# A change to a kernel

A Trainium2 kernel in raw Bass. Each change is traced through the code before it is run; then its result is given, and at the end why.

## The inputs

From the reference program:

~~~python
D_MODEL = 1024
BATCH = 1
SEQ = 512
DEPTH = 1
CHUNK = 64
QBLK = 128
ATT_HEADS = 16
ATT_HEAD_DIM = 64
ATT_WIDTH = ATT_HEADS * ATT_HEAD_DIM
POOL_WINDOWS = (2, 4, 8, 16)
POOL_GROUPS = len(POOL_WINDOWS)
POOL_WIDTH = D_MODEL
POOL_GROUP_DIM = POOL_WIDTH // POOL_GROUPS
SSM_EXPAND = 2
SSM_INNER = SSM_EXPAND * D_MODEL
SSM_HEAD_DIM = 64
SSM_HEADS = SSM_INNER // SSM_HEAD_DIM
SSM_GROUPS = 4
SSM_HEADS_PER_GROUP = SSM_HEADS // SSM_GROUPS
SSM_STATE = 128
SSM_CONV = 4
SSM_CONV_DIM = SSM_INNER + 2 * SSM_GROUPS * SSM_STATE
N_BRANCHES = 3
N_EXPERTS = 16
N_EXPERT_GROUPS = 4
EXPERTS_PER_GROUP = N_EXPERTS // N_EXPERT_GROUPS
TOP_K = 2
EXPERT_DFF = 512
MOE_BLOCK = 256
DEEPNORM_ALPHA = (2 * DEPTH) ** 0.25
DEEPNORM_BETA = (8 * DEPTH) ** -0.25
LN_EPS = 1e-5
RMS_EPS = 1e-6
IN_SPLITS = (ATT_WIDTH, ATT_WIDTH, ATT_WIDTH, ATT_HEADS, POOL_WIDTH,
             SSM_INNER, SSM_CONV_DIM, SSM_HEADS, N_BRANCHES * D_MODEL)
IN_WIDTH = sum(IN_SPLITS)
DEPTH_2 = 2
def setup_inputs(seed=0):
    out = dict(first_inputs(seed))
    for name, value in second_inputs(seed + 1).items():
        if name != "x":
            out[name + "_2"] = value
    return out
def setup_inputs(seed=0):
    import zlib
    import numpy as np
    out = dict(_drawn_inputs(seed))
    spreads = {}
    factors = {'b_forget': 44.68,
     'pool_scale': 3.384,
     'conv_b': 8.0,
     'd_skip': 6.687,
     'ssm_norm_w': 3.836,
     'b_ada': 2.943,
     'ln_ffn_b': 2.697,
     'mla_q_norm_2': 8.0,
     'mla_kv_norm_2': 8.0,
     'ssm_log_dt_2': 61.976,
     'ssm_a_re_2': 64.0,
     'ssm_a_im_2': 55.736,
     'ssm_b_re_2': 64.0,
     'ssm_b_im_2': 64.0,
     'ssm_c_re_2': 64.0,
     'ssm_c_im_2': 64.0,
     'ssm_b_glu_2': 64.0,
     'mlp_b1_2': 8.0,
     'mlp_b2_2': 6.092,
     'mod_mix_b_2': 8.0,
     'mod_ffn_b_2': 5.072,
     'ln_mix_b_2': 3.735,
     'ln_ffn_b_2': 3.889}
    for name, (base, spread) in spreads.items():
        noise = np.random.default_rng([zlib.crc32(name.encode()), seed]).standard_normal(out[name].shape)
        drawn = base * np.exp(spread * noise) if base else spread * noise
        out[name] = __import__('jax').numpy.asarray(drawn.astype(out[name].dtype))
    for name, factor in factors.items():
        out[name] = (out[name] * factor).astype(out[name].dtype)
    return out
~~~

## The kernel

This version passes the check below. Parts that the changes do not touch are left out, as marked.

~~~python
from contextlib import ExitStack, contextmanager
import math
import concourse.bass as bass
from concourse import mybir
F32 = mybir.dt.float32
I32 = mybir.dt.int32
F32R = mybir.dt.float32r
ALU = mybir.AluOpType
ACT = mybir.ActivationFunctionType
AX = mybir.AxisListType
P = 128
D = 1024
KD = D // P
T = 512
TB = T // P
STRIP = 512
FT = STRIP // P
HALF = STRIP // 2
HT = HALF // P
HEADS, HD = 16, 64
# ... lines 21 to 28 left out
U0 = F0 + HEADS
# ... lines 30 to 38 left out
NE, EG, DFF = 16, 4, 512
KE = DFF // P
# ... lines 41 to 47 left out
GC, STATE = 16, 64
# ... lines 49 to 73 left out
    for name, rows in VECTORS:
# ... lines 75 to 104 left out
        self.ps = stack.enter_context(nc.psum_tensor("banks", [P, 8, 512], F32))
    def sb(self, name, shape, dt=F32, stack=None):
        row = 4 * math.prod(shape[1:])
        return (stack or self.stack).enter_context(self.nc.sbuf_tensor(name, shape, dt, align_bytes=ALIGN if row >= ALIGN else 32))
# ... lines 109 to 121 left out
def constant_tiles(k):
    places, groups = vector_places()
    k.places = places
    k.ident = k.sb("ident", [P, P])
    k.ones = k.sb("ones", [P, P])
    k.future_mask = k.sb("future_mask", [P, P])
    k.past_cap = k.sb("past_cap", [P, P])
    k.cols = k.sb("cols", [P, groups * P])
    k.eps_ln = k.sb("eps_ln", [P, 1])
    k.eps_rms = k.sb("eps_rms", [P, 1])
    k.silu_c = k.sb("silu_c", [P, 2, KD])
    k.mod = k.sb("mod", [P, 48 + 4 * 24])
    k.x = k.sb("x", [P, KD, T])
# ... lines 135 to 140 stand in the diff
    ps, places, w_in, w_ada = k.ps, k.places, k.ins["w_in"][0], k.ins["w_ada"][0]
    groups = vector_places()[1]
    rows_of = {"conv_w": "k (j p) -> (k j) p", "ssm_a_re_2": "(two j) s -> j two s", "ssm_a_im_2": "(two j) s -> j two s"}
    HK = KD // 2
    STRIPS, WHOLE = 4, 2
    ADDED = tuple(st for st in range(STRIPS) if st != WHOLE)
    QK, QS = 2, 4
    with k.stage("opening", "rows_zeroed", "first_rows", "rows_loaded", *(f"x_loaded{b}" for b in range(TB)), "pool_step", "consts_ready",
                 "first_turned", "params_turned", "params_copied", "block_turned", "x_copied", "summed", "mean_ready", "squared", "log_done",
                 "root_done", "scaled", "n_turned", "n_copied", "exp_done", "silu_step", "silu_done", *(f"strip{n}" for n in range(2 * STRIPS)),
                 "vec_step", "acc_done", "whole_done", "cols_summed", "mod_step", "forget_loaded", "w_high", "w_low", "h_act", "h_dve",
                 "h_high", "h_low", "products_done") as (block, s, sb):
        rows = sb("rows", [P, groups, P])
# ... lines 154 to 158 left out
        f_raw, f_parts = sb("f_raw", [P, KD, P]), sb("f_parts", [P, 2, KD, P], F32R)
# ... lines 160 to 181 left out
        def _(sp):
# ... lines 183 to 187 left out
            for n in range(2 * STRIPS):
                src = columns(w_ada[n % 2 * HK * P:(n % 2 + 1) * HK * P, :], n // 2 * STRIP)
                sp.dma_start(half_strip(n), src).then_inc(s[f"strip{n}"], 16)
# ... lines 191 to 195 left out
        def _(pool):
            pool.memset(rows[:], 0.0).then_inc(s["rows_zeroed"], 1)
            pool.memset(k.ident[:], 0.0).then_inc(s["pool_step"], 1)
            pool.memset(k.ones[:], 1.0).then_inc(s["pool_step"], 1)
            pool.memset(k.future_mask[:], 0.0).then_inc(s["pool_step"], 1)
# ... lines 201 to 204 left out
            pool.affine_select(out=k.ident[:], in_=k.ident[:], compare_op=ALU.not_equal, fill=1.0, base=0,
                               pattern=[[-1, P]], channel_multiplier=1).then_inc(s["consts_ready"], 1)
            pool.affine_select(out=k.future_mask[:], in_=k.future_mask[:], compare_op=ALU.is_ge, fill=NEG, base=0,
# ... lines 208 to 211 left out
        def _(pe):
            def turn_block(b):
                pe.wait_ge(s[f"x_loaded{b}"], 16)
                for c in range(KD):
                    mm = pe.transpose(ps[:, c, b * P:(b + 1) * P], xt[:, b, c * P:(c + 1) * P], k.ident[:])
                mm.then_inc(s["block_turned"], 1)
            def turn_tile(c):
# ... lines 219 to 222 left out
                for b in range(TB):
                    pe.wait_ge(s["scaled"], b + 1)
                    mm = pe.transpose(ps[:, c % 4, b * P:(b + 1) * P], xt[:, b, c * P:(c + 1) * P], k.ident[:])
# ... lines 226 to 236 left out
            def sum_strip(n):
                pe.wait_ge(s["acc_done"], n + 1)
                for f in range(FT):
                    mm = pe.matmul(ps[:, 6, FT * n + f:FT * n + f + 1], acc[:, n, f * P:(f + 1) * P], k.ones[:, 0:1], start=True, stop=True)
# ... lines 241 to 243 left out
            pe.transpose(ps[:, 7, 0:P], rows[:, 0, :], k.ident[:]).then_inc(s["first_turned"], 1)
# ... lines 245 to 255 left out
            for kk in range(KD):
                if kk == KD - 2:
                    pe.wait_ge(s["rows_loaded"], 16 * len(later_rows))
                    for g in range(1, groups):
                        mm = pe.transpose(ps[:, 1, (g - 1) * P:g * P], rows[:, g, :], k.ident[:])
# ... lines 261 to 268 left out
        def _(act):
            def exponent(j, name):
                at = places[name][0]
                act.activation(sig[:, j, :], k.cols[:, at:at + KD], ACT.Exp, scale=-1.0).then_inc(s["exp_done"], 1)
            def high(n):
                if n == 0:
                    act.wait_ge(s["forget_loaded"], 16)
                    act.activation(f_parts[:, 0], f_raw[:], ACT.Copy).then_inc(s["w_high"], 1)
# ... lines 277 to 321 left out
        def _(dve):
            step = Steps(dve, s["vec_step"])
            silu_step = Steps(dve, s["silu_step"])
            def silu(j, name):
                at = places[name][0]
                dve.wait_ge(s["exp_done"], j + 1)
# ... lines 328 to 354 left out
            def low(n):
                dve.wait_ge(s["w_high"], n + 1)
                raw, w = (f_raw[:], f_parts) if n == 0 else (k.qkv_raw[:, 0, n - 1], qkv[:, n - 1])
                dve.tensor_tensor(w[:, 1], raw, w[:, 0].bitcast(F32), ALU.subtract).then_inc(s["w_low"], 1)
# ... lines 359 to 382 left out
            for c in range(KD):
                dve.wait_ge(s["h_high"], c + 1)
                dve.tensor_tensor(k.hp[:, 1, c], q[:, c % QS, :], k.hp[:, 0, c].bitcast(F32), ALU.subtract).then_inc(s["h_low"], 1)
# ... lines 386 to 393 left out
def strip(k, slot, kt=KD):
# ... lines 395 to 397 left out
class Halves:
# ... lines 399 to 404 left out
        rows = lambda w, first: [columns(w[first:first + D, :], n * HALF, HALF) for n in range(o)]
# ... lines 406 to 426 left out
    def low(self, dve, n):
        dve.wait_ge(self.high_done, n + 1)
        dve.tensor_tensor(self.parts[:, n % 2, 1], raw_half(self.k, n), self.parts[:, n % 2, 0].bitcast(F32), ALU.subtract).then_inc(self.low_done, 1)
# ... lines 430 to 449 left out
class SplitProducts:
    SEMS = ("raw_loaded0", "raw_loaded1", "raw_loaded2", "raw_loaded3", "high_done", "low_done", "half_used", "x_high", "x_low")
    PRIMED = ("low_done", "half_used")
    def __init__(self, k, s, sb, parts=None):
# ... lines 454 to 458 left out
    def load(self, sp, n, src, base=0):
# ... lines 460 to 463 left out
        sp.dma_start(self.raw(n), src).then_inc(self.s[f"raw_loaded{n % 4}"], 16)
# ... lines 465 to 472 left out
    def low(self, dve, n, base=0):
        s = self.s
        dve.wait_ge(s["high_done"], base + n + 1)
        dve.tensor_tensor(self.parts[:, n % 2, 1], self.raw(n), self.parts[:, n % 2, 0].bitcast(F32),
                          ALU.subtract).then_inc(s["low_done"], 1)
# ... lines 478 to 488 left out
class SplitLinear(SplitProducts):
    HALVES = D // HALF
    def __init__(self, k, block, s, sb, w, x=None, then=None, x_parts=None, ahead=None, parts=None):
# ... lines 492 to 522 left out
    def vector(self, dve, epilogue=None):
        for kk in range(KD):
            if self.x is not None:
                dve.wait_ge(self.s["x_high"], kk + 1)
                dve.tensor_tensor(self.x_parts[:, 1, kk], self.x[:, kk, :], self.x_parts[:, 0, kk].bitcast(F32),
                                  ALU.subtract).then_inc(self.s["x_low"], 1)
# ... lines 529 to 535 left out
def scan_softmax(k, s, units, scores, p_tiles, pt_tiles, values, nmax, rsum, rinv):
    ps, n_units = k.ps, len(units)
    def tensor(pe, i):
        base = n_units * i
        def logits(n):
            if n >= 3:
                pe.wait_ge(s["exp_done"], 1 + base + n - 2)
            scores(pe, units[n], n % 3).then_inc(s["scores_done"], 1)
        def turn(n):
            pe.wait_ge(s["probs_done"], base + n + 1)
            if n >= 2:
                pe.wait_ge(s["turned_copied"], base + n - 1)
            for kb in range(units[n][1] + 1):
                mm = pe.transpose(ps[:, 3 + n % 2, kb * P:(kb + 1) * P], p_tiles[:, n % 3, kb * P:(kb + 1) * P], k.ident[:])
            mm.then_inc(s["turned"], 1)
        def weigh(n):
            rows, b = units[n]
            pe.wait_ge(s["turned_copied"], base + n + 1)
# ... lines 554 to 568 left out
    def vector(dve, i):
        base = n_units * i
        step = Steps(dve, s["soft_step"], 2 * base)
        def row_max(n):
            b = units[n][1]
            dve.wait_ge(s["scores_done"], 1 + base + n + 1)
            diagonal = ps[:, n % 3, b * P:(b + 1) * P]
            step(dve.tensor_tensor(diagonal, diagonal, k.future_mask[:], ALU.add))
            if n == 0:
                dve.wait_ge(s["exp_done"], 1 + base)
            dve.tensor_reduce(nmax[:, n:n + 1], ps[:, n % 3, 0:(b + 1) * P], AX.X, ALU.max, negate=True).then_inc(s["max_done"], 1)
        def normalise(n):
            b = units[n][1]
            dve.wait_ge(s["exp_done"], 1 + base + n + 1)
            step(dve.reciprocal(rinv[:, n:n + 1], rsum[:, n:n + 1]))
            row = p_tiles[:, n % 3, 0:(b + 1) * P]
            dve.tensor_scalar(row, row, rinv[:, n:n + 1], None, ALU.mult).then_inc(s["probs_done"], 1)
# ... lines 586 to 591 left out
    def scalar(act, i):
        base = n_units * i
        def exponent(n):
            b = units[n][1]
            act.wait_ge(s["max_done"], base + n + 1)
            if n >= 3:
                act.wait_ge(s["turned"], base + n - 2)
            act.activation(p_tiles[:, n % 3, 0:(b + 1) * P], ps[:, n % 3, 0:(b + 1) * P], ACT.Exp, bias=nmax[:, n:n + 1],
                           accum_out=rsum[:, n:n + 1]).then_inc(s["exp_done"], 1)
        def copy_turned(n):
            b = units[n][1]
            act.wait_ge(s["turned"], base + n + 1)
            if n >= 2:
                act.wait_ge(s["weighed"], 1 + base + n - 1)
            act.activation(pt_tiles[:, n % 2, 0:(b + 1) * P], ps[:, 3 + n % 2, 0:(b + 1) * P], ACT.Copy).then_inc(s["turned_copied"], 1)
# ... lines 607 to 611 left out
    return tensor, vector, scalar
SOFTMAX = ("scores_done", "exp_done", "probs_done", "turned", "turned_copied", "weighed", "max_done", "soft_step", "o_copied")
def attention_stage(k, o, scratch, parts, halves):
    ps, w_in = k.ps, k.ins["w_in"][0]
    pairs, duals = HEADS // 2, TB
    UNITS = 2 * duals
    MOD_SLOTS, MOD_HALVES = 3, 6
    MOD_STRIPS, MOD_KD = MOD_HALVES // 2, KD // 2
# ... lines 620 to 637 stand in the diff
        def _(sp):
            k.clear(sp)
            def load_mod(m):
                i, j = m // MOD_HALVES, m % MOD_HALVES
                layer, strip_no = i // (pairs // 2), i % (pairs // 2) * MOD_STRIPS + j // 2
                rows = slice(j % 2 * MOD_KD * P, (j % 2 + 1) * MOD_KD * P)
                w = mod_matrices[strip_no // (3 * D // STRIP)][layer][rows, :]
# ... lines 645 to 653 stand in the diff
                    if i == pairs - 1 and j == 0:
# ... lines 655 to 661 stand in the diff
        def _(pe):
            def project(i, j, first, last):
                bank = (4, 5, 7)[j] if i == 0 else 7
                if first == 0:
                    pe.wait_ge(s["w_low"], 3 * i + j + 1)
                    if i > 0 and j == 0:
                        pe.wait_ge(s["v_copied"], i)
                    elif i > 0:
                        pe.wait_ge(s["proj_copied"], 3 * i + j)
                for kk in range(first, last):
                    for n, (w, x) in enumerate(((0, 0), (0, 1), (1, 0))):
                        mm = pe.matmul(ps[:, bank, :], parts[:, j, w, kk, :], k.hp[:, x, kk, :], start=(kk == 0 and n == 0),
                                       stop=(kk == KD - 1 and n == 2))
                if last == KD:
                    mm.then_inc(s["proj_done"], 1)
            def turn_values(i):
                pe.wait_ge(s["proj_copied"], 3 * i + 3)
                for b in range(TB):
                    mm = pe.transpose(ps[:, 7, b * P:(b + 1) * P], vt[:, b * P:(b + 1) * P], k.ident[:])
# ... lines 681 to 700 stand in the diff
                    pe.wait_ge(s["probs_done"], unit + 1)
                    if unit >= 2:
                        pe.wait_ge(s["turned_copied"], unit - 1)
                    if hh == 0 and b == 0 and i > 0:
                        sum_mod(i - 1)
                    for kb in range(b + 1):
                        mm = pe.transpose(ps[:, 4 + hh, kb * P:(kb + 1) * P], p_tiles[:, unit % 4, kb * P:(kb + 1) * P], k.ident[:])
                    mm.then_inc(s["turned"], 1)
            def weigh(i, b):
# ... lines 710 to 713 left out
                pe.wait_ge(s["turned_copied"], UNITS * i + 2 * b + 2)
                for kb in range(b + 1):
                    for hh in range(2):
                        rows = slice(hh * HD, (hh + 1) * HD)
                        mm = pe.matmul(ps[rows, 6, b * P:(b + 1) * P], v[:, i % 2, kb, rows], pt_tiles[:, hh, kb * P:(kb + 1) * P],
                                       start=(kb == 0), stop=(kb == b))
                mm.then_inc(s["weighed"], 1)
            def sum_mod(i):
                pe.wait_ge(s["mod_used"], MOD_HALVES * (i + 1))
                for c in range(MOD_TILES):
                    mm = pe.matmul(ps[:, 4, HALF + c:HALF + c + 1], mod_sum[:, i % 2, c // FT, c % FT * P:(c % FT + 1) * P],
                                   k.ones[:, 0:1], start=True, stop=True)
                mm.then_inc(s["mod_summed"], 1)
# ... lines 727 to 733 stand in the diff
                    if b + 1 < duals:
                        scores(i, b + 1)
                    elif i + 1 < pairs:
                        scores(i + 1, 0)
                    if i + 1 < pairs:
                        if b < 3:
                            project(i + 1, b, 0, KD // 2)
# ... lines 741 to 745 left out
                    if i + 1 < pairs and b < 3:
                        project(i + 1, b, KD // 2, KD)
                    weigh(i, b)
            pe.wait_ge(s["turned_copied"], UNITS * pairs)
            sum_mod(pairs - 1)
        @block.scalar
        def _(act):
# ... lines 753 to 757 left out
            def evict(i, j):
                act.wait_ge(s["proj_done"], 3 * i + j + 1)
                dst = (qt[:, i % 2, :], kt[:, i % 2, :], vt)[j]
                src = ps[:, (4, 5, 7)[j] if i == 0 else 7, :]
                act.activation(dst, src, ACT.Copy, scale=-HD ** -0.5 if j == 0 else 1.0).then_inc(s["proj_copied"], 1)
# ... lines 763 to 765 left out
            def exponent(i, b):
                for hh in range(2):
                    unit, n = UNITS * i + 2 * b + hh, (b + 1) * P
                    act.wait_ge(s["max_done"], unit + 1)
                    if unit >= 4:
                        act.wait_ge(s["turned"], unit - 3)
                    at = unit % UNITS
                    act.activation(p_tiles[:, unit % 4, 0:n], ps[:, unit % 4, 0:n], ACT.Exp, bias=nmax[:, at:at + 1], scale=-1.0,
                                   accum_out=rsum[:, at:at + 1]).then_inc(s["exp_done"], 1)
            def copy_turned(i, b):
                for hh in range(2):
                    unit, n = UNITS * i + 2 * b + hh, (b + 1) * P
                    act.wait_ge(s["turned"], unit + 1)
                    if unit >= 2:
                        act.wait_ge(s["weighed"], (unit - 2) // 2 + 1)
                    act.activation(pt_tiles[:, hh, 0:n], ps[:, 4 + hh, 0:n], ACT.Copy).then_inc(s["turned_copied"], 1)
            def copy_mod(i):
                act.wait_ge(s["mod_summed"], i + 1)
                layer, first = i // (pairs // 2), i % (pairs // 2) * MOD_TILES
# ... lines 785 to 799 stand in the diff
            copy_values(0)
            exponent(0, 0)
            for i in range(pairs):
                for b in range(duals):
                    if b + 1 < duals:
                        exponent(i, b + 1)
                    elif i + 1 < pairs:
                        exponent(i + 1, 0)
# ... lines 808 to 811 left out
                    if i + 1 < pairs and b < 3:
                        evict(i + 1, b)
                        if i + 2 < pairs:
                            high(i + 2, b)
            copy_mod(pairs - 1)
        @block.vector
        def _(dve):
            def low(i, j):
                dve.wait_ge(s["w_high"], 3 * i + j + 1)
                dve.tensor_tensor(parts[:, j, 1], raw[:, i % 2, j], parts[:, j, 0].bitcast(F32), ALU.subtract).then_inc(s["w_low"], 1)
            def row_max(i, b):
                n = (b + 1) * P
# ... lines 824 to 831 stand in the diff
                for hh in range(2):
                    unit = UNITS * i + 2 * b + hh
                    at = unit % UNITS
                    dve.wait_ge(s["exp_done"], unit + 1)
                    dve.reciprocal(rinv[:, at:at + 1], rsum[:, at:at + 1]).then_inc(s["inv_done"], 1)
                for hh in range(2):
                    unit = UNITS * i + 2 * b + hh
                    at = unit % UNITS
                    dve.wait_ge(s["inv_done"], unit + 1)
                    row = p_tiles[:, unit % 4, 0:n]
                    dve.tensor_scalar(row, row, rinv[:, at:at + 1], None, ALU.mult).then_inc(s["probs_done"], 1)
# ... lines 843 to 846 left out
            def matvec(i, first, last):
                for n in range(first, last):
                    j, kk = n // MOD_KD, n % KD
                    m = MOD_HALVES * i + j
                    acc, w, by = mod_sum[:, i % 2, j // 2], mod_w[m % MOD_SLOTS][:, kk % MOD_KD, :], k.silu_c[:, 1, kk:kk + 1]
                    if kk % MOD_KD == 0:
                        dve.wait_ge(s[f"mod_loaded{m % MOD_SLOTS}"], 16 * (m // MOD_SLOTS + 1))
                    if kk == 0:
                        if i >= 2:
                            dve.wait_ge(s["mod_summed"], i - 1)
                        ins = dve.tensor_scalar(acc, w, by, None, ALU.mult)
                    else:
                        ins = dve.scalar_tensor_tensor(out=acc, in0=w, scalar=by, in1=acc, op0=ALU.mult, op1=ALU.add)
                    if kk % MOD_KD < MOD_KD - 1:
                        mod_step(ins)
# ... lines 862 to 869 stand in the diff
            forget(dve.tensor_scalar(f_v, ps[0:HEADS, 0, :], bias[:], None, ALU.add))
# ... lines 871 to 884 stand in the diff
                for b in range(duals):
                    if b + 1 < duals:
                        row_max(i, b + 1)
                    elif i + 1 < pairs:
                        row_max(i + 1, 0)
                    normalise(i, b)
                    if i > 0 and b == 0:
                        copy_out(i - 1)
                    if i + 2 < pairs and b >= 1:
                        low(i + 2, b - 1)
                    matvec(i, per * b, per * (b + 1))
            copy_out(pairs - 1)
        @block.gpsimd
        def _(pool):
            pool.wait_ge(s["mod_copied"], pairs)
# ... lines 900 to 913 left out
def ssm_column(t):
    kind, i, c = ssm_tiles()[t]
    if kind == "dt":
        return DT0
    if kind == "gate":
# ... lines 919 to 929 left out
def ssm_stage(k, ys, halves, plain):
    ps = k.ps
    H, NH = R_SSM, G_SSM * R_SSM
    NC = NC_SSM
# ... lines 934 to 946 left out
    with k.stage("ssm", "w_high", "w_low", "tile_done", "u_copied", "conv_step", "conv_done",
# ... lines 948 to 971 left out
        dt, acs, e, t1, t2, ones = (xbc[1][0:NH, n, :] for n in range(NC))
        acs_parts = sb("acs_parts", [NH, 2, T], F32R)
        pick = sb("pick", [NH, NH], F32R)
# ... lines 975 to 1163 left out
        def _(act):
# ... lines 1165 to 1235 left out
            act.activation(pick[:], k.ident[0:NH, 0:NH], ACT.Copy).then_inc(s["small_copied"], 1)
# ... lines 1237 to 1244 left out
            for i in range(G_SSM):
# ... lines 1246 to 1251 left out
                if i == 0:
# ... lines 1253 to 1257 left out
                    turned = ps[:, 5, 0:2 * TB * NH].rearrange("p (j c h) -> p j c h", j=2, c=TB)
                    act.activation(small[:, 0], turned[:, 0], ACT.Copy).then_inc(s["small_copied"], 1)
                    act.activation(small[:, 1], turned[:, 1], ACT.Copy, scale=-1.0).then_inc(s["small_copied"], 1)
# ... lines 1261 to 1291 left out
        def _(dve):
            conv_step = Steps(dve, s["conv_step"])
            out_step = Steps(dve, s["out_step"])
            def low(t):
                if t < TILES:
                    dve.wait_ge(s["w_high"], t + 1)
                    dve.tensor_tensor(parts[:, t % SPLITS, 1], raw[:, t % RAWS], parts[:, t % SPLITS, 0].bitcast(F32),
                                      ALU.subtract).then_inc(s["w_low"], 1)
# ... lines 1300 to 1361 left out
            def sums():
# ... lines 1363 to 1365 left out
                dve.tensor_scalar(ends_in[:, 0, :], k.ident[0:NH, 0:NH], acs[:, P - 1:P], None, ALU.mult).then_inc(s["acs_high"], 1)
# ... lines 1367 to 1369 left out
            def ends():
                dve.wait_ge(s["acs_high"], 2)
                dve.tensor_tensor(acs_parts[:, 1], acs, acs_parts[:, 0].bitcast(F32), ALU.subtract).then_inc(s["acs_low"], 1)
# ... lines 1373 to 1389 left out
            def mask_products(i):
                dve.wait_ge(s["cb_done"], i + 1)
                dve.tensor_tensor(cbm, ps[:, 3, :].rearrange("p (b n) -> p b n", b=TB),
                                  causal[:].rearrange("p (o n) -> p o n", o=1).to_broadcast([P, TB, P]), ALU.mult).then_inc(s["cb_ready"], 1)
# ... lines 1394 to 1424 left out
            dve.memset(ones, 1.0).then_inc(s["zeroed"], 1)
# ... lines 1426 to 1482 left out
ADA_FIRST, ADA_STRIPS = 4, 8
class LaterStrips:
# ... lines 1485 to 1489 left out
    def load(self, sp, n):
# ... lines 1491 to 1493 left out
        src = columns(self.w[n % 2 * HK * P:(n % 2 + 1) * HK * P, :], (ADA_FIRST + n // 2) * STRIP)
        sp.dma_start(self.ring[:, n % 2], src).then_inc(s[f"ada_loaded{n % 2}"], 16)
# ... lines 1496 to 1536 left out
def merge_stage(k, name, branch, halves, x, kt, merged):
    ps = k.ps
# ... lines 1539 to 1545 left out
    with k.stage(name, "x_high", "x_low", "gate_ready", "vec_step", "x_back", "ada_loaded0", "ada_loaded1", "ada_step", "ada_used", "ada_summed",
# ... lines 1547 to 1613 left out
        def _(dve):
            step = Steps(dve, s["vec_step"])
            def low(phase):
                for kk in range(KD):
                    dve.wait_ge(s["x_high"], KD * (phase - 1) + kk + 1)
                    dve.tensor_tensor(parts[:, 1, kk], x[:, (phase - 1) * KD + kk, :], parts[:, 0, kk].bitcast(F32),
                                      ALU.subtract).then_inc(s["x_low"], 1)
# ... lines 1621 to 1643 left out
def pool_stage(k, halves, pooled, merged):
    ps = k.ps
# ... lines 1646 to 1649 left out
    with k.stage("pool", "zeroed", "zeros_ready", "counted", "copied", "vec_step", "windowed", "w_loaded", "gate_ready", "tile_done",
# ... lines 1651 to 1676 left out
        def _(pool):
# ... lines 1678 to 1687 left out
            pool.dma_start(k.rows.rearrange("(p n) d -> p n d", p=P), zeros[:].to_broadcast([P, NBLK, D])).then_inc(k.rows_zeroed, 16)
# ... lines 1689 to 1727 left out
        def _(dve):
            step = Steps(dve, s["vec_step"])
            def window_means(n):
                for c in tiles(n):
                    g = c // gk
                    dve.wait_ge(s["copied"], c + 1)
                    src, bufs = u[:, c, :], (a, b)
                    for j in range(g + 1):
                        dst = bufs[j % 2]
                        step(dve.tensor_tensor(dst[:, PAD:], src[:, PAD:], src[:, PAD - 2 ** j:PAD + T - 2 ** j], ALU.add))
                        src = dst[:, :]
# ... lines 1739 to 1742 left out
                    dve.tensor_tensor(pooled[:, c, 0:PAD], src[:, PAD:2 * PAD], u[:, c, PAD:2 * PAD], ALU.subtract).then_inc(s["windowed"], 1)
# ... lines 1744 to 1762 left out
def residual_stage(k, name, halves, x, x_parts, alpha, gate, mod_rows, first, router):
    ps = k.ps
    base, N = halves.first[name], D // HALF
    norm_sems = [f"norm_{x}" for x in TokenNorm.SEMS]
    with k.stage(name, "x_high", "x_low", "x_scaled", "seventh_done", "evicted", "rows_stored", "router_loaded", "wide_ready", *norm_sems) as (block, s, sb):
# ... lines 1768 to 1814 left out
        def _(dve):
            step = Steps(dve, s["evicted"])
            for kk in range(KD):
                dve.wait_ge(s["x_high"], kk + 1)
                dve.tensor_tensor(x_parts[:, 1, kk], x[:, kk, :], x_parts[:, 0, kk].bitcast(F32), ALU.subtract).then_inc(s["x_low"], 1)
# ... lines 1820 to 1852 left out
ONE, SHIFT, BIAS, WIDE = NE, NE + 1, 2 * NE + 1, 2 * NE + 2
class Router:
# ... lines 1855 to 1858 left out
        self.wide = k.nc.alloc_sbuf_tensor_at("router_wide", [P, KD, WIDE], F32, offset=at)
        self.br = k.nc.alloc_sbuf_tensor_at("router_b", [P, NE], F32, offset=at + 4 * KD * WIDE)
    def load(self, sp, loaded):
        sp.dma_start(self.wide[:, :, SHIFT:SHIFT + NE], self.k.ins["w_router"].rearrange("(k p) n -> p k n", p=P)).then_inc(loaded, 16)
        sp.dma_start(self.br[:], self.k.ins["b_router"].rearrange("(o n) -> o n", o=1).to_broadcast([P, NE])).then_inc(loaded, 16)
    def widen(self, pool, shift, loaded, done):
        k, at = self.k, self.k.places["ln_mix_b"][0]
        pool.memset(self.wide[:, :, ONE:ONE + 1], 1.0).then_inc(done, 1)
        pool.tensor_copy(self.wide[:, :, BIAS:BIAS + 1], k.cols[:, at:at + KD].rearrange("p (k o) -> p k o", o=1)).then_inc(done, 1)
        pool.wait_ge(loaded, 32)
        for first, col in ((0, shift + KD), (SHIFT, shift)):
# ... lines 1870 to 1872 left out
            pool.tensor_tensor(self.wide[:, :, first:first + NE], self.wide[:, :, SHIFT:SHIFT + NE], by, ALU.mult).then_inc(done, 1)
class Experts:
# ... lines 1875 to 1882 left out
        self.rows = k.rows.rearrange("(p n) d -> p n d", p=P)
# ... lines 1884 to 1900 left out
    def load(self, sp, n, h, e=None):
# ... lines 1902 to 1905 left out
        if h < 4:
            src = w.rearrange("e (p k) n -> p (e k) n", p=P)[:, h % 2 * KE:(h % 2 + 1) * KE, :]
        else:
            src = w.rearrange("e (k p) n -> p (e k) n", p=P)[:, :, h % 2 * STRIP:(h % 2 + 1) * STRIP]
        sp.dma_start(self.raw(h).rearrange("p (k n) -> p k n", k=KE), src).then_inc(self.raw_loaded[h], 16)
# ... lines 1911 to 1919 left out
    def low(self, dve, n, h):
        dve.wait_ge(self.high_done, self.done[n, h])
        dve.tensor_tensor(self.low_part(h), self.raw(h), self.high_part(h).bitcast(F32), ALU.subtract).then_inc(self.low_done, 1)
# ... lines 1923 to 1929 left out
def routing_stage(k, m, mod_rows, router):
    ps = k.ps
# ... lines 1932 to 1935 left out
    with k.stage("routing", "consts_ready", "centred", "x_copied", "x_kept", "n_ready", "rows_ready", "rows_loaded", "wide_loaded", "scaled", "x_ready", "y_turned",
# ... lines 1937 to 1940 left out
        wide, const = router.wide, sb("const", [P, WIDE])
# ... lines 1942 to 1958 left out
        ones = sb("one_each", [P, NE])
        cnt, over, end, late = (sb(n, [P, NE]) for n in ("cnt", "over", "end", "late"))
        passed_by, pos, q, slot, low, cmp = (sb(n, [P, TB, NE]) for n in ("passed_by", "pos", "q", "slot", "low", "cmp"))
# ... lines 1962 to 1966 left out
        def _(sp):
            k.clear(sp)
            for j in (1, 0):
                sp.dma_start(both_b[:, j, :], mod_rows[j:j + 1, :].to_broadcast([P, D])).then_inc(s["wide_loaded"], 16)
# ... lines 1971 to 1981 left out
        def _(pool):
# ... lines 1983 to 1985 left out
            pool.memset(ones[:], 1.0).then_inc(s["consts_ready"], 1)
# ... lines 1987 to 2007 left out
        def _(pe):
# ... lines 2009 to 2036 left out
            pe.matmul(ps[0:2, 3, 0:P], pair[:, 0, :], k.ident[:], start=True, stop=True).then_inc(s["pair_turned"], 1)
# ... lines 2038 to 2046 left out
            pe.matmul(ps[:, 3, TB * NE:2 * TB * NE], k.ones[:], flat, start=True, stop=True).then_inc(s["pos_done"], 1)
# ... lines 2048 to 2219 left out
def experts_stage(k, m):
    ps = k.ps
    w1, w3, w2 = k.ins["w_exp_gate"][0], k.ins["w_exp_up"][0], k.ins["w_exp_down"][0]
    with ExitStack() as tiles, k.stage("experts", "x_turned", "x_high", "x_low", "sig_done", "gated", "hidden_done", "hidden_turned", "hidden_high", "hidden_low",
# ... lines 2224 to 2323 left out
        def _(act):
            wide = ps[:, 0:2, :].rearrange("p b n -> p (b n)")
# ... lines 2326 to 2385 left out
        def _(dve):
            wide = ps[:, 0:2, :].rearrange("p b n -> p (b n)")
# ... lines 2388 to 2436 left out
    ps = k.ps
    with k.stage("combine", "gate_loaded", "x_loaded", "first_scaled", "added", "vec_step", "mean_ready", "squared", "log_done", "root_done", "normed", "turned",
                 "x_ready") as (block, s, sb):
        rows = [m.plain[:, 2 * j:2 * j + 2].rearrange("p h n -> p (h n)").rearrange("p (b d) -> p b d", b=TB) for j in range(2)]
# ... lines 2441 to 2526 left out
    ps = k.ps
# ... lines 2528 to 2613 left out
def rotate(step, dve, out, src, raw, swapped, cos, sin, scale, last=None):
# ... lines 2615 to 2628 left out
        self.k, self.s, self.ps = k, s, k.ps
# ... lines 2630 to 2639 left out
    ps = k.ps
    scale = 1.0 / math.sqrt(NOPE + ROPE)
# ... lines 2642 to 2791 left out
                dve.tensor_reduce(u.nmax[:, g:g + 1], ps[:, g % 3, 0:n], AX.X, ALU.max, negate=True).then_inc(s["max_done"], 1)
# ... lines 2793 to 2797 left out
                dve.tensor_scalar(row, row, u.rinv[:, g:g + 1], None, ALU.mult).then_inc(s["probs_done"], 1)
# ... lines 2799 to 2825 left out
class TokenNorm:
# ... lines 2827 to 2838 left out
    def pe_sums(self, pe):
        s, ones = self.s, self.k.ones[:]
        pe.wait_ge(s["d_added"], KD - 3)
        pe.matmul(self.mean, ones, self.d_sum, start=True, stop=False)
        pe.wait_ge(s["q_added"], KD - 3)
        pe.matmul(self.var, ones, self.q_sum, start=True, stop=False)
# ... lines 2845 to 2861 left out
        act.activation(self.q_sum, self.mean, ACT.Square, scale=1.0 / D).then_inc(s["spread"], 1)
# ... lines 2863 to 2867 left out
        act.activation(self.rstd, self.rstd, ACT.Exp, scale=-0.5).then_inc(s["root_done"], 1)
# ... lines 2869 to 2880 left out
        before = self.x[:, 0, :] if c == 1 else self.d_sum
# ... lines 2882 to 2887 left out
        before = self.sq[:, 0, :] if c == 1 else self.q_sum
# ... lines 2889 to 2918 left out
def tail_stage(k, layer, w_mix, x_parts, big, divided, out=None, ahead=None, beside=None):
    ps, w1, w2 = k.ps, k.ins["mlp_w1_2"][layer], k.ins["mlp_w2_2"][layer]
    mix, ffn, last = 48 + 24 * layer, 96 + 24 * layer, out is not None
    STEPS, RES = 2, KD // HT
    HK = K2 // STEPS
# ... lines 2924 to 3176 left out
            def low(n):
                dve.wait_ge(s["high_done"], n + 1)
                dve.tensor_tensor(w_part(n, 1), raw_half(k, n), w_part(n, 0).bitcast(F32), ALU.subtract).then_inc(s["low_done"], 1)
# ... lines 3180 to 3265 left out
class S5Tables:
    def __init__(self, k, decay):
# ... lines 3268 to 3274 left out
        self.responses = k.nc.dram_tensor("s5_kernels", (P, 2 * S5_TILES * GC), F32, kind="Internal").ap()
S5_PART = 8
class S5Parameters:
# ... lines 3278 to 3282 left out
    def __init__(self, k, sb):
        J, C = S5_TILES, S5_CHUNK
# ... lines 3285 to 3432 left out
class S5Responses:
    SEMS = ("c_loaded", "d_loaded", "zeroed", "vec_step", "c_turned", "c_copied", "x_out", "v_loaded")
    PART = S5_PART
    def __init__(self, k, par, room, sb):
        J = S5_TILES
# ... lines 3438 to 3473 left out
    def copy_c(self, act):
        k, s = self.k, self.s
        act.wait_ge(s["zeroed"], 1)
        for r in range(2):
            for g2, side in enumerate(S5_SIDES):
                act.wait_ge(s["c_turned"], 2 * r + g2 + 1)
                src = k.ps[side, 4 + 2 * r + g2, :].rearrange("p (j c) -> p j c", c=GC)
                for dst in (self.c[side, r], self.c_both[side, r, :, g2, :]):
                    act.activation(dst, src, ACT.Copy, scale=1.0 if r == 0 else -1.0).then_inc(s["c_copied"], 1)
    def vector(self, dve, tab):
# ... lines 3484 to 3486 left out
        eye = k.ident[S5_LAST, P - GC:P].rearrange("p (g j c) -> p g j c", g=1, j=1).to_broadcast([P - 96, 2, J, GC])
# ... lines 3488 to 3512 left out
def s5_stage(k, tab, par, resp, u, g, g_parts, parts, raw):
    ps = k.ps
    J, C, JQ = S5_TILES, S5_CHUNK, S5_PART
# ... lines 3516 to 3521 left out
    with k.stage("s5", "v_loaded", "turn_loaded", "zeroed", "k_done", "k_copied", "k_final", "k_stored", "k_loaded", "b_turned", "b_copied",
# ... lines 3523 to 3538 left out
        def _(sp):
# ... lines 3540 to 3546 left out
            for l in range(S5_HALF):
                for g2 in range(2):
                    at = g2 * STATE + l * GC
                    src = tab.responses[l * GC:, :].rearrange("(d c) (g n) -> g c d n", c=GC, g=2)[g2]
# ... lines 3551 to 3562 left out
        def _(pe):
# ... lines 3564 to 3573 left out
            def turn_b(n):
                v = resp.v(n)
                for i in range(4):
# ... lines 3577 to 3581 left out
                    for j in range(JQ):
                        for side in sides:
                            src = v[r][side, j, S5_HALF * h:S5_HALF * (h + 1), :].rearrange("p l c -> p (l c)")
# ... lines 3585 to 3663 left out
        def _(act):
# ... lines 3665 to 3692 left out
            def copy_out(b):
                for n in range(2):
                    act.wait_ge(s["o_turned"], 2 * b + n + 1)
                    for g2 in range(2):
                        dst = g[:, of(b)[g2], :].rearrange("p (j l) -> p l j", l=C)[:, 4 * n:4 * n + 4, :]
                        src = ps[:, 6 + n, :].rearrange("p (l g j) -> p l g j", l=4, g=2)[:, :, g2, :]
# ... lines 3699 to 3785 left out
            def low(b):
                for i, c in enumerate(of(b)):
                    dve.wait_ge(s["g_high"], 2 * b + i + 1)
                    dve.tensor_tensor(g_parts[:, 1, c], g[:, c, :], g_parts[:, 0, c].bitcast(F32), ALU.subtract).then_inc(s["g_low"], 1)
# ... lines 3790 to 3807 left out
    ps, w = k.ps, k.ins["ssm_w_glu_2"][0]
# ... lines 3809 to 3882 left out
class S5Input:
    HK = KD // 2
# ... lines 3885 to 3893 left out
        rows, cols = slice(n % 2 * self.HK * P, (n % 2 + 1) * self.HK * P), slice(n // 2 * STRIP, (n // 2 + 1) * STRIP)
# ... lines 3895 to 3898 left out
    def low(self, dve, n, done):
        dve.tensor_tensor(self.half_of(n, 1), self.raw(n), self.half_of(n, 0).bitcast(F32), ALU.subtract).then_inc(done, 1)
def s5_in_stage(k, u, source, tab, resp):
    ps = k.ps
    HK, LOADS = source.HK, source.LOADS
# ... lines 3904 to 3958 left out
        sb = lambda n, shape: k.sb(n, shape, stack=branch)
# ... lines 3960 to 4047 left out
~~~

## The check

Each version is built for the chip and then run in the instruction-level simulator with its race detector on. The run must end, and the outputs must be finite and agree with the reference within bounds. A version can fail by a data race, a semaphore race, a deadlock, NaN or inf, wrong values, a read of memory that it has not written, or a refusal by the build. The simulator fills memory that was never written with NaN and refuses most reads of bytes that still belong to an earlier tile.

## Change 1, to the kernel above

~~~diff
--- before.py
+++ after.py
@@ -135,6 +135,7 @@
     k.rows = k.nc.dram_tensor("expert_rows", (NBLK * P, D), F32, kind="Internal").ap()
     k.token_x = k.nc.dram_tensor("token_x", (P, TB * D), F32, kind="Internal").ap()
     k.x_store = k.nc.dram_tensor("x_store", (P, KD * T), F32, kind="Internal").ap()
+    k.forget_store = k.nc.dram_tensor("forget_store", (HEADS, T), F32, kind="Internal").ap()
     k.col = lambda name, j=0: k.cols[:, places[name][0] + j:places[name][0] + j + 1]
 FIRST_ROWS = ("c", "b_ada", "pool_scale", "conv_b", "ssm_norm_w", "ln_mix_g", "ln_mix_b")
 def opening_stage(k, plain, xt, xn, qkv):
@@ -620,18 +621,17 @@
     MOD_TILES = MOD_STRIPS * FT
     mod_matrices = (k.ins["mod_mix_w_2"], k.ins["mod_ffn_w_2"])
     with k.stage("attention", "bias_loaded", "forget_step", "forget_act", "w_high", "w_low", "proj_done", "proj_copied", "v_turned", "v_copied",
-                 "f_high", "f_ready", "scores_done", "max_done", "exp_done", "inv_done", "probs_done", "turned", "turned_copied",
+                 "f_summed", "f_stored", "f_loaded0", "f_loaded1", "mask_ready", "scores_done", "max_done", "exp_done", "inv_done", "probs_done", "turned", "turned_copied",
                  "weighed", "o_copied", "mod_loaded0", "mod_loaded1", "mod_loaded2", "mod_step", "mod_used", "mod_summed",
                  "mod_copied", "mod_out", primed=("w_high", "w_low") * 3 + ("proj_done",)) as (block, s, sb):
         raw, mod_w = k.qkv_raw, k.mod_w
         bias = sb("bias", [HEADS, 1])
-        f_v, f_e, f_ln, ones, neg_f = (scratch[0:HEADS, j, :] for j in (0, 1, 2, 3, 7))
+        f_v, f_e, f_ln, ones, f_sum = (scratch[0:HEADS, j, :] for j in (0, 1, 2, 3, 7))
         qt, kt = sb("qt", [P, 2, T]), sb("kt", [P, 2, T])
         v = sb("v", [P, 2, TB, P])
         p_tiles, pt_tiles, vt = scratch[:, 0:4, :], scratch[:, 4:6, :], scratch[:, 6, :]
-        wide_mask = sb("wide_mask", [P, T])
-        f_parts = sb("f_parts", [HEADS, 2, T], F32R)
-        pick = sb("pick", [HEADS, HEADS], F32R)
+        f_rows = sb("f_rows", [P, 2, 2, T])
+        eye, mask = sb("eye", [P, P], F32R), sb("mask", [P, P], F32R)
         nmax, rsum, rinv = sb("nmax", [P, UNITS]), sb("rsum", [P, UNITS]), sb("rinv", [P, UNITS])
         mod_sum = sb("mod_sum", [P, 2, MOD_STRIPS, STRIP])
         @block.sync
@@ -645,9 +645,22 @@
                 if m >= MOD_SLOTS:
                     sp.wait_ge(s["mod_used"], m - MOD_SLOTS + 1)
                 sp.dma_start(mod_w[m % MOD_SLOTS], columns(w, strip_no % (3 * D // STRIP) * STRIP)).then_inc(s[f"mod_loaded{m % MOD_SLOTS}"], 16)
+            def load_forget(i):
+                src = k.forget_store[2 * i:2 * i + 2, :].rearrange("(o h) t -> o h t", o=1).to_broadcast([P, 2, T])
+                sp.dma_start(f_rows[:, i % 2], src).then_inc(s[f"f_loaded{i % 2}"], 16)
             sp.dma_start(bias[:], k.ins["b_forget"].rearrange("l h -> h l")).then_inc(s["bias_loaded"], 16)
+            for j in range(MOD_SLOTS):
+                load_mod(j)
+            sp.wait_ge(s["f_summed"], 1)
+            sp.dma_start(k.forget_store, f_sum).then_inc(s["f_stored"], 16)
+            sp.wait_ge(s["f_stored"], 16)
+            load_forget(0)
+            load_forget(1)
             for i in range(pairs):
                 for j in range(MOD_HALVES):
+                    if i >= 1 and i + 1 < pairs and j == MOD_SLOTS:
+                        sp.wait_ge(s["max_done"], UNITS * i)
+                        load_forget(i + 1)
                     if j == (MOD_SLOTS if i == 0 else 0) and i + 2 < pairs:
                         sp.wait_ge(s["w_low"], 3 * (i + 1))
                         load_qkv(k, sp, i + 2)
@@ -655,7 +668,8 @@
                         sp.wait_ge(s["w_low"], 3 * pairs)
                         for n in range(3):
                             halves.load(sp, n)
-                    load_mod(MOD_HALVES * i + j)
+                    if MOD_HALVES * i + j >= MOD_SLOTS:
+                        load_mod(MOD_HALVES * i + j)
             sp.wait_ge(s["mod_used"], MOD_HALVES * pairs - 2)
             halves.load(sp, 3)
         @block.tensor
@@ -681,20 +695,16 @@
                 mm.then_inc(s["v_turned"], 1)
             def scores(i, b):
                 n = (b + 1) * P
-                wide = max(n, HALF)
+                if b == 0:
+                    pe.wait_ge(s["proj_copied"], 3 * i + 2)
+                for hh in range(2):
+                    unit, rows = UNITS * i + 2 * b + hh, slice(hh * HD, (hh + 1) * HD)
+                    if unit >= 4:
+                        pe.wait_ge(s["exp_done"], unit - 3)
+                    pe.matmul(ps[:, unit % 4, 0:n], qt[rows, i % 2, b * P:n], kt[rows, i % 2, 0:n], start=True, stop=False)
                 for hh in range(2):
                     unit = UNITS * i + 2 * b + hh
-                    if unit >= 4:
-                        pe.wait_ge(s["exp_done"], unit - 3)
-                    if b == 0:
-                        pe.wait_ge(s["proj_copied"], 3 * i + 2)
-                    for x in range(2):
-                        pe.matmul(ps[:, unit % 4, 0:wide], pick[:, 2 * i + hh:2 * i + hh + 1].to_broadcast([HEADS, P]),
-                                  f_parts[:, x, 0:wide], start=(x == 0), stop=False)
-                for hh in range(2):
-                    unit, rows = UNITS * i + 2 * b + hh, slice(hh * HD, (hh + 1) * HD)
-                    pe.matmul(ps[:, unit % 4, 0:n], qt[rows, i % 2, b * P:n], kt[rows, i % 2, 0:n], start=False,
-                              stop=True).then_inc(s["scores_done"], 1)
+                    pe.matmul(ps[:, unit % 4, b * P:n], eye[:], mask[:], start=False, stop=True).then_inc(s["scores_done"], 1)
             def turn(i, b):
                 for hh in range(2):
                     unit = UNITS * i + 2 * b + hh
@@ -727,7 +737,7 @@
             project(0, 1, 0, KD)
             project(0, 2, 0, KD)
             turn_values(0)
-            pe.wait_ge(s["f_ready"], 4)
+            pe.wait_ge(s["mask_ready"], 2)
             scores(0, 0)
             for i in range(pairs):
                 for b in range(duals):
@@ -785,15 +795,14 @@
                 at = 48 + 48 * (first // (3 * KD)) + 3 * KD * layer + first % (3 * KD)
                 act.activation(k.mod[:, at:at + MOD_TILES], ps[:, 4, HALF:HALF + MOD_TILES], ACT.Copy).then_inc(s["mod_copied"], 1)
             act.preload_act_table_set("natural_log_exp_and_others")
-            act.activation(pick[:], k.ident[0:HEADS, 0:HEADS], ACT.Copy, scale=-1.0).then_inc(s["f_ready"], 1)
+            act.activation(eye[:], k.ident[:], ACT.Copy).then_inc(s["mask_ready"], 1)
+            act.activation(mask[:], k.future_mask[:], ACT.Copy, scale=-1.0).then_inc(s["mask_ready"], 1)
             act.wait_ge(s["forget_step"], 3)
             act.activation(f_e, f_e, ACT.Exp).then_inc(s["forget_act"], 1)
             act.wait_ge(s["forget_act"], 1)
             act.activation(f_ln, f_e, ACT.Ln, bias=1.0).then_inc(s["forget_act"], 1)
             evict(0, 0)
             high(1, 0)
-            act.wait_ge(s["forget_step"], 6)
-            act.activation(f_parts[:, 0], neg_f, ACT.Copy).then_inc(s["f_high"], 1)
             for j in range(1, 3):
                 evict(0, j)
                 high(1, j)
@@ -824,8 +833,10 @@
                 for hh in range(2):
                     unit = UNITS * i + 2 * b + hh
                     at = unit % UNITS
+                    if b == 0 and hh == 0:
+                        dve.wait_ge(s[f"f_loaded{i % 2}"], 16 * (i // 2 + 1))
                     dve.wait_ge(s["scores_done"], unit + 1)
-                    dve.tensor_tensor_reduce(out=ps[:, unit % 4, 0:n], in0=ps[:, unit % 4, 0:n], in1=wide_mask[:, T - n:T], scale=1.0,
+                    dve.tensor_tensor_reduce(out=ps[:, unit % 4, 0:n], in0=ps[:, unit % 4, 0:n], in1=f_rows[:, i % 2, hh, 0:n], scale=1.0,
                                              scalar=3e38, op0=ALU.add, op1=ALU.min, accum_out=nmax[:, at:at + 1]).then_inc(s["max_done"], 1)
             def normalise(i, b):
                 n = (b + 1) * P
@@ -862,8 +873,6 @@
                     else:
                         ins.then_inc(s["mod_used"], 1)
                         dve.wait_ge(s["mod_used"], m + 1)
-            dve.memset(wide_mask[:, 0:T - P], 0.0).then_inc(s["f_ready"], 1)
-            dve.tensor_scalar(wide_mask[:, T - P:], k.future_mask[:], -1.0, None, ALU.mult).then_inc(s["f_ready"], 1)
             forget = Steps(dve, s["forget_step"])
             forget(dve.memset(ones, 1.0))
             dve.wait_ge(s["bias_loaded"], 16)
@@ -871,14 +880,10 @@
             forget(dve.scalar_tensor_tensor(out=f_e, in0=f_v, scalar=-1.0, in1=f_v, op0=ALU.mult, op1=ALU.min))
             dve.wait_ge(s["forget_act"], 2)
             forget(dve.tensor_scalar(f_v, f_v, 0.0, None, ALU.min))
-            forget(dve.tensor_tensor(f_ln, f_ln, f_v, ALU.subtract))
-            forget(dve.tensor_tensor_scan(neg_f, ones, f_ln, 0.0, ALU.mult, ALU.add))
-            low(1, 0)
-            dve.wait_ge(s["f_high"], 1)
-            dve.tensor_tensor(f_parts[:, 1], neg_f, f_parts[:, 0].bitcast(F32), ALU.subtract).then_inc(s["f_ready"], 1)
-            low(1, 1)
-            low(1, 2)
-            dve.wait_ge(s["f_ready"], 4)
+            forget(dve.tensor_tensor(f_ln, f_v, f_ln, ALU.subtract))
+            dve.tensor_tensor_scan(f_sum, ones, f_ln, 0.0, ALU.mult, ALU.add).then_inc(s["f_summed"], 1)
+            for j in range(3):
+                low(1, j)
             row_max(0, 0)
             per = MOD_HALVES * MOD_KD // duals
             for i in range(pairs):
~~~

### Trace

1. Hunks in order.
- `constant_tiles`: adds the DRAM tensor `forget_store` (16, 512).
- Stage head: semaphores `f_high`, `f_ready` go; `f_summed`, `f_stored`, `f_loaded0/1`, `mask_ready` come.
- Tiles: `neg_f` becomes `f_sum` (scratch slot 7); `wide_mask`, `f_parts`, `pick` go; `f_rows` [P,2,2,T], `eye`, `mask` (F32R) come.
- SP: `load_forget`, mod loads 0..2 hoisted, a store and reload of `f_sum`, a load for pair i+1 at j == 3, and a guard on `load_mod`.
- PE `scores`: q·k now opens banks `unit % 4`, and an `eye`/`mask` product on columns b*P:n closes them. The start wait is `mask_ready` 2.
- ACT: `pick` copy replaced by two copies; `forget_step` 6 and `f_high` go.
- DVE: `row_max` adds `f_rows` instead of `wide_mask`; the forget chain changes sign; the `f_ready` waits go.

2. Sign check. The old sum was `f_ln - min(f_v,0)`, scanned into -F, and `pick` carried -1, so PSUM gained +F[key]. Now `f_v - f_ln` is the log-sigmoid, its scan is F, and `row_max` adds `f_rows` = F. `qt` still carries `-HD ** -0.5`, so PSUM ends as -qk + F[key]. The min goes to `nmax`, and `scale=-1.0` in the exponent gives exp(qk - F - max). The values agree.

3. Mask. `mask` is `future_mask` times -1, as the last P columns of `wide_mask` were. `wide_mask[:, T-n:T]` put zeros on 0:b*P and the mask on b*P:n. The new product eye.T @ mask lands on b*P:n, query rows by key columns, untransposed. For b = 0 it covers 0:128; for b = 3 it covers 384:512. The value of `NEG` is left out; a finite one times zero adds nothing off the diagonal.

4. Accumulation. The first matmul now has `start=True` over 0:n, which covers the second's b*P:n. For b = 2, columns 0:384 are overwritten and marked, and 256:384 accumulate. The Trainium skill's PSUM page says `first_mm` clears the whole bank; the two open groups sit in banks unit%4 and (unit+1)%4, for instance 0 and 1, so neither clears the other. Columns 0:b*P never get `stop=True`, yet DVE reads them. The same page says `last_mm` has no observable effect, so the data stand.

5. Does `scores_done` cover the q·k product too? It is attached to the later mask product; the Trainium skill's TensorE page gives matmul completion in program order. The two row tiles of q·k write different banks. The mask product uses all 128 rows, so it is not a separate row tile running beside them. Reuse of a bank keeps `exp_done >= unit - 3`: unit 4 needs 1, which is the exponent of unit 0.

6. Removed wait `f_ready` 4 in PE. It used to order DVE's read of `ps[0:HEADS, 0, :]` before `scores(0, 0)` writes bank 0. Is that read now loose? PE's `scores(0,0)` waits `proj_copied` 2. ACT gives its first `proj_copied` in `evict(0, 0)`, which follows `act.wait_ge(s["forget_step"], 3)` on ACT. Steps are ones 1, `f_v` 2, `f_e` 3, so the bank 0 read has completed. The order survives by that route.

7. `mask_ready` is raised only by the two ACT copies, each by 1, so 2 means both tiles written. They read `k.ident` and `k.future_mask`, both constants of an earlier stage. `eye` and `mask` are written as F32R by ACT, as `pick` was; both operands are F32R and span 128 partitions.

8. Scratch aliasing. `p_tiles` 0..3 are `f_v`, `f_e`, `f_ln`, `ones`. The exponent of unit 0 writes slot 0 after `max_done` 1. That `row_max` waits `f_loaded0` 16, which SP issues after `f_stored` 16 and `f_summed` 1. So the scan has read slots 2 and 3 before any exponent. Slot 7 is outside `p_tiles`, `pt_tiles` and `vt`, and the store has finished reading it too.

9. Scan's own inputs. It is no longer wrapped in `forget`, but the line before is. The `Steps` body is left out; its call takes an instruction already issued, and the chain `step(reciprocal)` then `tensor_scalar` on `rinv` needs the wait to come after the increment. With that, `f_ln` is complete before the scan. The ACT wait on `forget_step` 6 is gone, which matters since only 5 are now given; `forget_step` 3 remains reachable.

10. DRAM round trip. The store is awaited at 16 before `load_forget(0)` and `(1)`. The DMA page of the Trainium skill gives the full completion count as proof that data landed. Rows 2i, 2i+1 are broadcast to [P,2,T], matching `f_rows[:, i % 2]` and head hh. Last pair: rows 14 and 15, in bounds.

11. Ring of `f_rows`. Loads inside the loop occur for i = 1..6, giving pairs 2..7. At i = 1 the wait is `max_done` 8: all of pair 0's reads of slot 0 are done. At i = 6 it is 48: pair 5's reads of slot 1 are done, before pair 7 lands. Counts: pair 2 waits `f_loaded0` 32, pair 7 waits `f_loaded1` 64, the fourth load there. A later load starts only after `row_max` consumed the earlier one, so fills cannot mix.

12. Deadlock? At i = 1, SP has passed `load_mod(8)`, waiting `mod_used` 6, then waits `max_done` 8. DVE issues pair 0's last `row_max` at i = 0, b = 2, before its matvec there. DVE at i = 1 can use halves 6..8 before needing half 9, and `max_done` 8 is already on its way. `row_max(2, 0)` comes at i = 1, b = 3. By b = 2 the matvec touches n = 16, half 10, whose load is queued behind `load_forget(2)`; that load needs nothing from b = 2. At i = 6 the same shift holds.

13. Start-up. SP blocks on `f_summed` only after `bias` and three mod loads are issued. DVE needs `bias_loaded` and `forget_act` 2; ACT needs `forget_step` 3. None needs SP past its `f_summed` wait. DVE's `low(1, j)` needs ACT `high(1, j)`, which follow `evict(0, j)` and PE's first projections. `scores(0,0)` needs no DVE step beyond 3. Mod loads 0..2 are skipped in the loop by the guard, so each m is loaded once.

14. Operands. `tensor_tensor_reduce` takes one PSUM and one SBUF fp32 input, as before. PSUM and SBUF shapes are both [P, n].

15. Space. Added 8192 + 512 + 512 bytes; removed 2048 + 4096 + 64. Growth is about 3008 bytes per partition. The total cannot be formed, since the other allocations are left out. Semaphores grow by three names.

16. Weighing. No printed line shows a fault. The riskiest new access is PE's write of bank 0 without the old `f_ready` wait; ACT's `forget_step` 3 before `evict(0, 0)`, together with PE's `proj_copied` 2, closes it. The remaining doubts are SBUF room and the columns 0:b*P that get no `stop=True`. The forecast is a pass.

Verdict before the run: it passes the check (chance of passing: 83 in 100).

### Result

The version passed the check. It also gave the right result on a Trainium2 chip.

## Why change 1 passed

A near version deadlocked:

~~~text
DeadlockException: Deadlock detected!
simulate(): machine quiescent with 11 timeline(s) still parked — deadlock:
  Core 0: DVE waits for SP, SP waits for DVE.
  The program has branches, so an instruction said to be still to come may never run.
  Core 0: DVE is stuck at I-2960 (EventSemaphore, just before kernel.py:839): attention_f_loaded0 (Sem178) is 16 and must be >= 32. SP I-676 (DMACopy, kernel.py:650) would add 16, but comes 2 instructions after I-672, where SP is stuck; 2 more instructions would add to it.
[cut]
~~~

From that version to this one:

~~~diff
--- before.py
+++ after.py
@@ -659,7 +659,7 @@
             for i in range(pairs):
                 for j in range(MOD_HALVES):
-                    if i >= 2 and j == MOD_SLOTS:
-                        sp.wait_ge(s["max_done"], UNITS * (i - 1))
-                        load_forget(i)
+                    if i >= 1 and i + 1 < pairs and j == MOD_SLOTS:
+                        sp.wait_ge(s["max_done"], UNITS * i)
+                        load_forget(i + 1)
                     if j == (MOD_SLOTS if i == 0 else 0) and i + 2 < pairs:
                         sp.wait_ge(s["w_low"], 3 * (i + 1))
~~~

The place most likely to break is the order of SP's loads. DVE issues `row_max(i + 1, 0)` in pair i at b = 3, before that block's `matvec`, so pair i+1's rows must be requested before SP needs any later `mod_used`.

The near version issued `load_forget(i)` at j == 3 of trip i. For pair 2 it stood behind `load_mod(12)`, `load_mod(13)` and `load_mod(14)`, which wait for `mod_used` 10, 11 and 12. DVE, at `row_max(2, 0)`, had finished n = 0..17 of pair 1, so `mod_used` was 6 + 4 = 10. SP likely parked on 11, in `load_mod(13)`; the message shown does not name its semaphore. It does show DVE needing `attention_f_loaded0` at 32 with 16 present. The two further adders match pairs 4 and 6.

Here `if i >= 1 and i + 1 < pairs and j == MOD_SLOTS:` puts `load_forget(2)` after `load_mod(8)`, which needs only `mod_used` 6, reached at the end of pair 0. `sp.wait_ge(s["max_done"], UNITS * i)` needs 8, given by `row_max(0, 3)` at i = 0, b = 2. Both precede DVE's wait, and the same wait keeps slot i+1 free of pair i-1's reads.

The deciding rule comes from the code: a queue runs its waits in order, so no increment may stand behind a wait that its waiter can satisfy only after it has received that increment. The message confirms it.

The trace in hindsight. Step 12 decided it: it placed `load_forget(2)` after `load_mod(8)` and before the `row_max(2, 0)` that needs it, the order which the near version lacked. Recounted, its 6, 8, half 10 and the last trip's shift hold. Step 11 closed reuse of the slots, with waits of 32 and 64 correct.

Step 16 ranks bank 0 as the riskiest access; the near version's run points to the load order of step 12 instead.

Step 9 rested on the left-out body of `Steps`, and step 3 on the left-out `NEG`. The pass settles both for the simulator, as well as step 15's room in SBUF. The correct chip run agrees with step 4, where columns 0:b*P get no `stop=True`.

To carry over. When a prefetch is added to a DMA queue that also waits for buffers to be released, find the first instruction that consumes it, including one issued a pair early, and check that no wait ahead of the prefetch needs work that can come only after that instruction.
